# A change to a kernel

A Trainium2 kernel in raw Bass. Each change is traced through the code before it is run; then its result is given, and at the end why.

## The inputs

From the reference program:

~~~python
D_MODEL = 1024
BATCH = 1
SEQ = 512
DEPTH = 1
CHUNK = 64
N_HEADS_A = 4
HEAD_DIM_A = 64
WIDTH_A = N_HEADS_A * 2 * HEAD_DIM_A
Q_BLOCK = 128
N_HEADS_B = 8
HEAD_DIM_B = 64
WIDTH_B = N_HEADS_B * HEAD_DIM_B
N_PREV_CHUNKS = 8
REL_CLIP = 128
IN_COLS = 3 * WIDTH_A + 3 * WIDTH_B + 2 * D_MODEL
N_EXPERTS = 32
TOP_K = 4
D_FF = 1024
SWIGLU_ALPHA = 1.702
SWIGLU_LIMIT = 7.0
EXPERT_BLOCK = 128
DEEPNORM_ALPHA = (2 * DEPTH) ** 0.25
DEEPNORM_BETA = (8 * DEPTH) ** -0.25
LN_EPS = 1e-5
HEAD_DIM = D_MODEL // 16
NSA_HEADS = 6
NSA_KV_GROUPS = 2
NSA_HPG = NSA_HEADS // NSA_KV_GROUPS
CMP_BLOCK = 32
CMP_STRIDE = 16
CMP_HIDDEN = 2 * HEAD_DIM
SLC_BLOCK = 64
SLC_TOPN = 16
WINDOW = 512
NSA_QBLOCK = 64
FORCE_BONUS = 1000.0
NEG_BIG = -1e30
LB_FLOOR = 1e-30
SB_HEADS = 4
SB_QBLOCK = 128
HG_HEADS = 6
HG_KDIM = HEAD_DIM
HG_VDIM = HEAD_DIM
HG_CHUNK = 64
NUM_BUCKETS = 32
MAX_DISTANCE = 128
D_NSA = NSA_HEADS * HEAD_DIM
D_KV = NSA_KV_GROUPS * HEAD_DIM
D_SB = SB_HEADS * HEAD_DIM
def setup_inputs(seed=0):
    out = dict(first_inputs(seed))
    for name, value in second_inputs(seed + 1).items():
        if name != "x":
            out[name + "_2"] = value
    return out
def setup_inputs(seed=0):
    import zlib
    import numpy as np
    out = dict(_drawn_inputs(seed))
    spreads = {}
    factors = {'b_gate': 8.0,
     'lambda_q1': 24.477,
     'lambda_k1': 3.869,
     'lambda_q2': 4.906,
     'lambda_k2': 6.718,
     'subln_w': 5.452,
     'rel_bias': 8.0,
     'w_branch_b': 3.459,
     'b_router': 8.0,
     'b_exp_in': 8.0,
     'b_exp_out': 8.0,
     'cmp_pos_2': 8.0,
     'w_ck1_2': 5.547,
     'w_ck2_2': 5.529,
     'hg_norm_w_2': 5.943,
     'rel_bias_2': 5.089,
     'ln_b_2': 2.667}
    for name, (base, spread) in spreads.items():
        noise = np.random.default_rng([zlib.crc32(name.encode()), seed]).standard_normal(out[name].shape)
        drawn = base * np.exp(spread * noise) if base else spread * noise
        out[name] = jnp.asarray(drawn.astype(out[name].dtype))
    for name, factor in factors.items():
        out[name] = (out[name] * factor).astype(out[name].dtype)
    return out
~~~

## The kernel

This version passes the check below. Parts that the changes do not touch are left out, as marked.

~~~python
import math
import concourse.bass as bass
from concourse import mybir
from contextlib import ExitStack
F32 = mybir.dt.float32
BF16 = mybir.dt.bfloat16
F32R = mybir.dt.float32r
I32 = mybir.dt.int32
U32 = mybir.dt.uint32
ALU = mybir.AluOpType
ACT = mybir.ActivationFunctionType
AX = mybir.AxisListType
ds = bass.ds
P = 128
D = 1024
S = 512
NT = S // P
NK = D // P
NEG = -1e30
BEYOND = 3e38
LN_EPS = 1e-5
# ... lines 22 to 24 left out
HD = 64
WA = 512
NE, TOPK, FF = 32, 4, 1024
# ... lines 28 to 33 left out
C_ID, C_GT, C_LT, C_ONE, C_IOTA, C_DIST, C_P, C_END = 0, 128, 256, 384, 512, 640, 1152, 1160
# ... lines 35 to 46 left out
NEAR = 1 << NEAR_LEVELS
# ... lines 48 to 61 left out
    def sb(self, name, shape, dt=F32):
        return self.stack.enter_context(self.nc.sbuf_tensor(f"{self.name}_{name}", shape, dt))
    def overlaid(self, name, shape):
        return overlaid(self.nc, self.stack, f"{self.name}_{name}", shape)
    def sem(self, name):
        if self.spent is None:
            return self.stack.enter_context(self.nc.semaphore(f"{self.name}_{name}"))
        self.spent.append(self.nc.alloc_semaphore(f"{self.name}_{name}"))
        return self.spent[-1]
    def block(self):
        return self.stack.enter_context(self.nc.Block())
# ... lines 73 to 75 left out
        self.done = {n: 0 for n in names}
    def __getitem__(self, name):
        return self.sems[name]
    def counted(self, **counts):
        for name, count in counts.items():
            self.done[name] += count
def statistics(nc, k, i, halves=(0, 1)):
    for c in halves:
        nc.vector.bn_stats(k.stats[:, i, 6 * c:6 * c + 6], k.x[:, i, 512 * c:512 * c + 512])
class Split:
    def __init__(self, hi, lo, whole=None):
        self.hi, self.lo, self.whole = hi, lo, whole
# ... lines 88 to 90 left out
    nc.tensor.matmul(out, lhs.hi, rhs.hi, start=start, stop=False)
    nc.tensor.matmul(out, lhs.hi, rhs.lo, start=False, stop=False)
    return nc.tensor.matmul(out, lhs.lo, rhs.hi, start=False, stop=stop)
# ... lines 94 to 98 left out
NORM_SEMS = ("gain_in", "shift_in", "var_ready", "std_ready", "normed", "transposed", "copied", "hi_copied", "saved")
# ... lines 100 to 107 left out
        self.nc, self.k, self.x, self.mv = nc, k, x, st.sb("mv", [P, NT, 2])
        self.ve, self.std, self.r, self.t = (st.sb(a, [P, NT]) for a in ("ve", "std", "r", "t"))
    def variance(self, dve, a, b):
        for i in range(a, b):
            self.nc.vector.bn_aggr(self.mv[:, i, :], self.k.stats[:, i, :])
        dve.drain()
        return self.nc.vector.tensor_scalar(self.ve[:, a:b], self.mv[:, a:b, 1], LN_EPS, None, ALU.add)
# ... lines 115 to 117 left out
        nc, ve, r, t = self.nc, self.ve[:, a:b], self.r[:, a:b], self.t[:, a:b]
# ... lines 119 to 134 left out
    def scaled(self, i, part=slice(0, D)):
# ... lines 136 to 148 left out
        gain_in, shift_in, var_ready, std_ready, normed, transposed, copied, hi_copied = (k.norm[x] for x in NORM_SEMS[0:8])
        if save is not None:
            saved, saves = k.norm["saved"], k.norm.done["saved"]
        block = st.block()
        @block.sync
        def _(sp):
            if ahead is not None:
                load_ahead(sp, k, ahead)
            if save is not None:
                for i in range(NT):
                    sp.wait_ge(normed, n * NT + i + 1)
                    sp.dma_start(save[i * P:(i + 1) * P, :], x[:, i, :]).then_inc(saved, 16)
                sp.wait_ge(saved, saves + 16 * NT)
            if following:
                sp.wait_ge(normed, (n + 1) * NT)
                load_norm(sp, k, *following)
        @block.vector
        def _(dve):
            if done < NT:
                rows.variance(dve, done, NT).then_inc(var_ready, 1)
                dve.wait_ge(std_ready, stds + 1)
                rows.inverse(dve, done, NT)
            if done == 0:
                dve.wait_ge(gain_in, 16 * n + 16)
                dve.wait_ge(shift_in, 16 * n + 16)
            for i in range(done, NT):
                rows.row(dve, i).then_inc(normed, 1)
            if x_t is not None:
                for c in range(NK):
                    dve.wait_ge(hi_copied, n * NK + c + 1)
                    split_lower(nc.vector, k.bank[c % 4][:, :], x_t.hi[:, c, :], x_t.lo[:, c, :]).then_inc(copied, 1)
        @block.scalar
        def _(act):
            if done < NT:
                act.wait_ge(var_ready, stds + 1)
                rows.deviation(done, NT).then_inc(std_ready, 1)
            if x_t is not None:
                for c in range(NK):
                    act.wait_ge(transposed, n * NK + c + 1)
                    nc.scalar.copy(x_t.hi[:, c, :], k.bank[c % 4][:, :]).then_inc(hi_copied, 1)
        if x_t is not None:
            @block.tensor
            def _(pe):
                for c in range(NK):
                    if c >= 4:
                        pe.wait_ge(copied, n * NK + c - 3)
                    for i in range(NT):
                        if c == 0:
                            pe.wait_ge(normed, n * NT + i + 1)
                        last = nc.tensor.transpose(k.bank[c % 4][:, i * P:(i + 1) * P],
                                                   x[:, i, c * P:(c + 1) * P], k.ident)
                    last.then_inc(transposed, 1)
    k.norm.counted(normed=NT, std_ready=1, saved=16 * NT if save is not None else 0)
# ... lines 202 to 205 left out
COLUMN_SEMS = ("rows_landed", "cols_ps", "cols_ready", "scaled", "taken", "hi", "lo", "late_hi", "late_lo")
# ... lines 207 to 216 left out
        rows_in, cols, full = st.sb("norm_rows", [2 * NK, P]), st.sb("norm_cols", [P, 2 * NK]), st.sb("full", [P, 3, S])
        offset = st.sb("offset", [P, NT])
# ... lines 219 to 222 left out
        rows_landed, cols_ps, cols_ready, scaled, taken, v_hi, v_lo, unit_hi, unit_lo = (
            k.columns[a] for a in COLUMN_SEMS)
        v_ps, next_hi = st.sem("v_ps"), st.sem("next_hi")
        norm = RowNorm(nc, k, st, k.x)
        gain_in, shift_in, var_ready, std_ready, normed, transposed, copied, hi_copied = (
            k.norm[n] for n in NORM_SEMS[0:8])
        block = st.block()
# ... lines 230 to 399 left out
    k.norm.counted(normed=NT, std_ready=1)
    k.columns.counted(rows_landed=32, cols_ps=1, cols_ready=1, scaled=NT + 1, taken=NK, hi=4, lo=4, late_hi=2, late_lo=2)
# ... lines 402 to 409 left out
NORM_LAG, TURN_LAG, VALUE_LAG, RING = 1, 2, 3, 4
TURNED, WEIGHED, PROJECTED, FIRST_PROJECTED = (4, 5), 6, 7, (7, 2)
class Pairs:
    def __init__(self, units, items, mixed=False):
        self.units, self.items, self.per_unit, self.mixed = units, items, len(items), mixed
# ... lines 415 to 429 left out
    b.update((name, k.attention[name]) for name in ATTENTION_SEMS)
# ... lines 431 to 484 left out
                    last = nc.tensor.matmul(to[:, it["cols"]], pt[:, 0, j * P:(j + 1) * P], it["v"](u, 0, j),
                                            start=j == 0, stop=j == len(blocks) - 1)
# ... lines 487 to 489 left out
                        last = nc.tensor.matmul(to[HD * m:HD * m + HD, it["cols"]], it["v"](u, m, j),
                                                pt[0:rows, m, cols], start=it["first"] and j == 0,
                                                stop=it["last"] and j == it["weighs"][-1][0])
# ... lines 493 to 512 left out
                nc.vector.tensor_tensor(e, pair_scores(k, t, keys), it["bias"](u), ALU.add)
# ... lines 514 to 540 left out
                    nc.vector.tensor_tensor(l[:, 1:2], l[:, 1:2], it["scale"](u, 1), ALU.mult)
# ... lines 542 to 604 left out
        block = st.block()
        @block.vector
        def _(dve):
            dve.wait_ge(k.band_table_in, 16)
            nc.vector.memset(table[0:HD, :, S - HD:S], NEG)
def wait_carrier(engine, carrier):
    engine.tensor_tensor(carrier[:, 0:1], carrier[:, 1:2], carrier[:, 1:2], ALU.add)
UNIT_SEMS = ("w0_in", "w1_in", "w_hi", "w_split", "projected", "evacuated", "v_hi", "v_lo", "v_ps", "v_sb")
# ... lines 613 to 624 left out
        done = 0 if first is None else 1
# ... lines 626 to 637 left out
        w0_in, w1_in, w_hi, w_split, projected, evacuated, v_hi, v_lo, v_ps, v_sb = (k.units[x] for x in UNIT_SEMS)
# ... lines 639 to 650 left out
        block = st.block()
# ... lines 652 to 654 left out
        def _(sp):
            for u in range(split, units):
                if beside is not None and u == 2:
                    following(sp)
                if u == 1 and len(v_rows):
                    sp.wait_ge(v_ps, vp0 + len(v_rows))
                if u >= 2:
                    sp.wait_ge(projected, projected0 + (u - 1) * projections)
                for dma in load(sp, u, raw[u % 2]):
                    dma.then_inc(w_in[u % 2], 16)
            if following is not None and beside is None:
                sp.wait_ge(projected, projected0 + units * projections)
                following(sp)
        @block.gpsimd
        def _(pool):
            for u in range(split, units):
                for n in range(projections):
                    pool.wait_ge(w_hi, split0 + u * projections + n + 1)
                    split_lower(nc.gpsimd, raw[u % 2][:, n, :, :], upper[u % 2][:, n, :, :],
                                lower[u % 2][:, n, :, :]).then_inc(w_split, 1)
# ... lines 675 to 787 left out
    k.attention.counted(scored=items.n, out_copied=2 * units)
    k.units.counted(w0_in=loads * ((units + 1) // 2 - done), w1_in=loads * (units // 2 - (split - done)),
                    w_split=(units - split) * projections, projected=(units - done) * projections, evacuated=2 * units,
                    v_hi=NT if early else 0, v_ps=len(v_rows), v_sb=len(v_rows))
def attention_item(i, keys, q, kt, bias, v, scale, first=True, last=True):
# ... lines 793 to 797 left out
def first_attention_stage(nc, name, k, w, first_q, first_k, bias, scale, copy_out, upper_out=None, mixed=False,
                          following=None, projected_values=False, first=None, opened=False, prepare=None):
# ... lines 800 to 816 left out
        heads_stage(nc, name, k, load, 2, Pairs(4, items, mixed), v, q, copy_out, upper_out, keys=kt,
                    following=following, projected_values=projected_values, first=first, opened=opened, prepare=prepare)
HEADS_SEMS = ("ready", "transposed", "sum_ready", "std_ready", "weight_in", "weight_ready", "tile_out")
# ... lines 820 to 825 left out
        ready, transposed, sum_ready, std_ready, weight_in, weight_ready, tile_out = (
            k.heads[x] for x in HEADS_SEMS)
# ... lines 828 to 840 left out
        block = st.block()
        @block.sync
        def _(sp):
            if heads:
                with nc.allow_non_contiguous_dma(reason="a column of weights"):
                    sp.dma_start(wcol[:, :], weight).then_inc(weight_in, 16)
            if ahead is not None:
                ahead(sp)
# ... lines 849 to 936 left out
    k.heads.counted(transposed=tiles, ready=1 if heads else 0)
# ... lines 938 to 954 left out
        w_hi, w_lo, first_lo = st.sem("w_hi"), st.sem("w_lo"), st.sem("first_lo")
# ... lines 956 to 958 left out
        block = st.block()
# ... lines 960 to 979 left out
        def _(pool):
            def split(p, f):
                for n, part in enumerate((GATES, BRANCHES)):
                    pool.wait_ge(w_hi, f * 2 + n + 2)
                    split_lower(nc.gpsimd, raw[p][:, part, :], upper[p][:, part, :], w[p].lo[:, part, :])\
                        .then_inc(w_lo, 1)
            split(1, 1)
            with pool.Fori(1, NK // 2) as q:
                for p in range(2):
                    split(p, q * 2 + p)
# ... lines 990 to 1088 left out
OUTPUT_SEMS = ("w0_in", "w1_in", "w0_hi", "m_hi", "m_lo", "w_hi", "w_lo", "product", "added")
# ... lines 1090 to 1102 left out
    o, norm, stds = k.output.done["w0_in"], k.norm.done["normed"] // NT, k.norm.done["std_ready"]
    with Stage(nc, name) as st:
        rows = RowNorm(nc, k, st, x)
        gain_in, shift_in, var_ready, std_ready, normed = (k.norm[n] for n in NORM_SEMS[0:5])
# ... lines 1107 to 1113 left out
        _, w1_in, _, m_hi, m_lo, w_hi, w_lo, product, added = (k.output[n] for n in OUTPUT_SEMS)
        block = st.block()
        @block.sync
        def _(sp):
            sp.dma_start(raw1[:, :, :], column_tiles(w_dram, 512, 512)).then_inc(w1_in, 16)
            if also is not None:
                also(sp)
            if save is not None:
                for i in range(READY):
                    sp.wait_ge(normed, norm * NT + i + 1)
                    sp.dma_start(save[i * P:(i + 1) * P, :], x[:, i, :]).then_inc(saved, 16)
                for c, part in enumerate(LAST_PARTS):
                    sp.wait_ge(normed, norm * NT + READY + c + 1)
                    sp.dma_start(save[READY * P:S, part], x[:, READY, part]).then_inc(saved, 16)
                sp.wait_ge(saved, saves + 16 * NT + 16)
        @block.scalar
        def _(act):
            for t in range(split, NK):
                if z is not None:
                    nc.scalar.activation(sg[:, t - split, :], gate_bank(k, t), ACT.Sigmoid).then_inc(z.sg, 1)
            for t in range(split, NK):
                if z is not None:
                    act.wait_ge(z.gated, t + 1)
                nc.scalar.copy(m.hi[:, t, :], m_t[:, t, :]).then_inc(m_hi, 1)
            act.wait_ge(w1_in, 16 * o + 16)
            for t in range(NK):
                nc.scalar.copy(w[1].hi[:, t, :], raw1[:, t, :]).then_inc(w_hi, 1)
            for i in range(groups):
                act.wait_ge(var_ready, stds + i + 1)
                rows.deviation(i, i + 1).then_inc(std_ready, 1)
# ... lines 1144 to 1200 left out
    k.output.counted(w0_in=1)
    k.norm.counted(std_ready=READY)
PIECES, INNER = 12, 8
LOADED, SPLIT = 8, 4
SUM_BANKS = (0, 1, 2, 3), (6, 7, 4, 5)
# ... lines 1206 to 1209 left out
def route_stage(nc, k, A, r):
    n0, t0, v0 = k.norm.done["normed"] // NT, k.norm.done["std_ready"], k.norm.done["saved"]
    with Stage(nc, "route", k.spent) as st:
# ... lines 1213 to 1231 left out
        before = st.sb("before", [P, MAX_BLOCKS, NE], BF16)
        rest, places, isnone = (st.sb(n, [P, MAX_BLOCKS]) for n in ("rest", "places", "isnone"))
        total, weighted = st.sb("total", [P, 2], I32), st.sb("weighted", [P, NT, TOPK, NE])
# ... lines 1235 to 1237 left out
        gain_in, shift_in, var_ready, std_ready, normed, transposed, copied, hi_copied, saved = (
# ... lines 1239 to 1245 left out
        block = st.block()
# ... lines 1247 to 1269 left out
        def _(pool):
            nc.gpsimd.iota(token_no[:, :], pattern=[[P, NT], [0, TOPK]], base=1,
                           channel_multiplier=1).then_inc(token_no_ready, 1)
            pool.wait_ge(weights_ready, 1)
            nc.gpsimd.tensor_tensor(weighted[:, :, :, :], pick[:, :, :, :],
                                    r.weight[:, :, :].unsqueeze(3).to_broadcast([P, NT, TOPK, NE]), ALU.mult)
            pool.drain()
            for c in range(1, TOPK):
                nc.gpsimd.tensor_tensor(weighted[:, :, 0, :], weighted[:, :, 0, :], weighted[:, :, c, :], ALU.add)
                pool.drain()
            nc.gpsimd.tensor_copy(r.share[:, :, :, :], weighted[:, :, 0:1, :].to_broadcast([P, NT, 3, NE]))
# ... lines 1281 to 1327 left out
        def _(act):
# ... lines 1329 to 1343 left out
            for i in range(NT):
                last = nc.scalar.activation(r.weight[:, i, :], top[:, i, 0:TOPK], ACT.Exp, bias=nmax[:, i:i + 1],
                                            accum_out=wsum[:, i:i + 1])
# ... lines 1347 to 1471 left out
    k.norm.counted(normed=NT, std_ready=1, saved=16 * NT)
    k.split.counted(lo_ready=1, hi_ready=1)
def experts_stage(nc, k, A, r):
    with Stage(nc, "moe", k.spent) as st:
        ring, lower, piece_in = r.ring, r.lower, r.piece_in
# ... lines 1477 to 1481 left out
        second_hi, second_lo = (k.x_parts.lo[:, 4 + 2 * n:6 + 2 * n, :].rearrange("p a (b t) -> p (a b) t", t=P)
# ... lines 1483 to 1486 left out
        y, row_f, onehot = r.y, st.sb("row_f", [P, 1]), k.x_parts.hi[:, 2, :]
        r.mixed_in = [st.sem(f"mixed{i}_in") for i in range(NT)]
        used, hi_ready, lo_ready = st.sem("used"), st.sem("hi_ready"), st.sem("lo_ready")
        x_ps, x_hi_ready, x_lo_ready, sel_ready = (st.sem(n) for n in ("x_ps", "x_hi_ready", "x_lo_ready", "sel_ready"))
        g_ready, u_ready, sg_ready, a_ready = (st.sem(n) for n in ("g_ready", "u_ready", "sg_ready", "a_ready"))
# ... lines 1492 to 1499 stand in the diff
        w2 = A["w_in_2"][0]
        def close_lower(engine, h):
            part = slice(2 * h, 2 * h + 2)
            split_lower(engine, k.ahead[:, part, :], r.up[:, part, :], k.ahead_lower[:, part, :])
        def at(q, p, scale, offset=0):
            return scale * p + offset if q is None else q * (2 * scale) + (scale * (2 + p) + offset)
# ... lines 1506 to 1513 left out
        def each_pair(eng, iteration, last, before=None):
# ... lines 1515 to 1530 left out
        def _(sp):
            def expert(j):
                return sp.value_load(r.expert_i[0:1, ds(j, 1)], min_val=0, max_val=NE - 1)
            def load(e, s, n, h):
                sp.wait_ge(used, n + 1)
                sp.dma_start(ring[s][:, :, :], weight_piece(A, e, h)).then_inc(piece_in[s], 16)
# ... lines 1537 to 1545 left out
            def last(rest):
# ... lines 1547 to 1554 left out
                        .then_inc(r.close_in[h], 16)
                    sp.dma_start(k.ahead[:, part, 3 * P:4 * P], column_tiles(w2, KW2)[:, part, :]).then_inc(r.close_in[h], 16)
# ... lines 1557 to 1562 stand in the diff
            def gather(p, j):
                nc.gpsimd.tensor_copy(tok[:, p:p + 1], r.token[:, ds(j, 1)])
# ... lines 1565 to 1568 left out
            def scatter(j, evacuated, done):
                pool.wait_ge(y_sb, evacuated)
                nc.gpsimd.tensor_copy(dst[:, :], r.row[:, ds(j, 1)])
# ... lines 1572 to 1576 left out
                pool.sem_inc(y_free, 1)
# ... lines 1578 to 1582 left out
            def before():
                for p in range(2):
                    nc.gpsimd.indirect_dma_start(
                        out=rows_in[p][:, :], out_offset=None, in_=k.h1[:, :],
# ... lines 1587 to 1594 stand in the diff
        def _(pe):
            def transpose_rows(p, loads):
# ... lines 1597 to 1603 left out
            def add_bias(p, bank):
                for c in range(2):
                    cols = 512 * (bank + c)
                    nc.tensor.matmul(k.bank[bank + c][:, :], sel[p][:, :], r.bias[:, cols:cols + 512],
                                     start=True, stop=False)
            def products(n, s, h, bank, hi, lo, biased=True, halves=(0, 1), counted=True):
                u, pair = h % SPLIT, h % 4
                pe.wait_ge(lo_ready, n + 1)
                for t in range(2):
                    f = 2 * pair + t
                    for c in halves:
                        to, cols = k.bank[bank + c][:, :], slice(512 * c, 512 * c + 512)
# ... lines 1616 to 1621 left out
            def transpose_half(half, ready):
                pe.wait_ge(a_ready, ready)
# ... lines 1624 to 1654 left out
            def last_products(rest, n, halves, counted=False):
                return products(rest * PIECES + (LAST + n), slot(0, 0, n), INNER + n, 4, a_hi, a_lo, biased=False,
                                halves=halves, counted=counted)
# ... lines 1658 to 1660 left out
            def row_product(i, c):
                to, hot, half = k.bank[SUM_BANKS[c][i]][:, :], onehot[:, i * P:(i + 1) * P], slice(512 * c, 512 * c + 512)
                nc.tensor.matmul(to, hot, r.y_lower[:, half], start=False, stop=False)
                return nc.tensor.matmul(to, hot, y_rest[:, half], start=False, stop=True)
            def last(rest):
# ... lines 1666 to 1683 left out
                pe.wait_ge(sums_ready, 3)
                for i in range(NT):
                    row_product(i, 0).then_inc(summed, 1)
                pe.wait_ge(sums_ready, 4)
# ... lines 1688 to 1694 stand in the diff
                    last_share = nc.tensor.transpose(k.bank[4][0:96, i * P:(i + 1) * P],
                                                     r.share[:, i, :, :].rearrange("p g e -> p (g e)"), k.ident)
# ... lines 1697 to 1701 left out
        def _(act):
            def tokens_hi(ready, hi=x_hi):
                for half in range(2):
                    act.wait_ge(x_ps, ready + half)
                    nc.scalar.copy(hi[:, 4 * half:4 * half + 4, :], k.bank[6 + half][:, :]).then_inc(x_hi_ready, 1)
            def output(done, free, j):
                act.wait_ge(used, done)
                act.wait_ge(y_free, free)
                for c in range(2):
                    nc.scalar.activation(y[:, 512 * c:512 * c + 512], k.bank[4 + c][:, :], ACT.Copy,
                                         scale=r.slot_weight[:, ds(j, 1)]).then_inc(y_sb, 1)
            def activations_hi(half, ready):
                act.wait_ge(a_ps, ready)
                nc.scalar.copy(a_hi[:, 4 * half:4 * half + 4, :], k.bank[6 + half][:, :]).then_inc(a_hi_ready, 1)
            def upper_part(s, h, loads, free):
# ... lines 1717 to 1719 left out
                nc.scalar.copy(upper[h % SPLIT][:, :, :], ring[s][:, :, :]).then_inc(hi_ready, 1)
            def gate_sigmoids(done, free):
# ... lines 1722 to 1724 left out
                for half in range(2):
                    nc.scalar.activation(sg2[half][:, :], k.bank[half][:, :], ACT.Sigmoid, scale=SWI).then_inc(sg_ready, 1)
# ... lines 1727 to 1747 left out
            def last(rest):
# ... lines 1749 to 1754 left out
                for h in range(4):
                    if h % 2 == 0:
# ... lines 1757 to 1767 stand in the diff
            def tokens_lo(ready, hi=x_hi, lo=x_lo):
                for half in range(2):
                    part = slice(4 * half, 4 * half + 4)
                    dve.wait_ge(x_hi_ready, ready + half)
                    nc.vector.tensor_tensor(lo[:, part, :].rearrange("p t n -> p (t n)"), k.bank[6 + half][:, :],
                                            hi[:, part, :].bitcast(F32).rearrange("p t n -> p (t n)"),
                                            ALU.subtract).then_inc(x_lo_ready, 1)
            def before():
                dve.drain().then_inc(y_free, 1)
            def select(j, p):
                nc.vector.tensor_scalar(sel[p][:, :], k.const[0:96, C_P + 1:C_P + 2].to_broadcast([96, P]),
                                        r.expert[0:96, ds(j, 1)], None, ALU.is_equal).then_inc(sel_ready, 1)
            def gated(half, ready):
                dve.wait_ge(sg_ready, ready)
# ... lines 1782 to 1790 left out
            def activations_lo(half, ready):
                part = slice(4 * half, 4 * half + 4)
                dve.wait_ge(a_hi_ready, ready)
                nc.vector.tensor_tensor(a_lo[:, part, :].rearrange("p t n -> p (t n)"), k.bank[6 + half][:, :],
                                        a_hi[:, part, :].bitcast(F32).rearrange("p t n -> p (t n)"),
                                        ALU.subtract).then_inc(a_lo_ready, 1)
# ... lines 1797 to 1800 left out
            def iteration(q, p):
# ... lines 1802 to 1828 left out
                if first:
# ... lines 1830 to 1832 left out
                    split_lower(nc.vector, k.bank[4][LOWER_SHARE, :], share_t[LOWER_SHARE, :], share_t[LOWER_SHARE, :])\
                        .then_inc(sums_ready, 1)
            def last(rest):
# ... lines 1836 to 1839 left out
                for half in range(2):
                    activations_lo(half, rest * 2 + 3 + half)
# ... lines 1842 to 1848 stand in the diff
                                                   row_f[:, 0:1], float(-P * i), ALU.subtract, ALU.is_equal)
                done.then_inc(sums_ready, 1)
                def output_rest(c):
                    half = slice(512 * c, 512 * c + 512)
                    dve.wait_ge(y_sb, rest * 2 + (3 + c))
# ... lines 1854 to 1872 stand in the diff
    m, t0 = k.norm.done["normed"] // NT, k.norm.done["std_ready"]
    h0, l0, c0, p0, q0 = (k.split.done[a] for a in ("hi_ready", "lo_ready", "copied", "projected", "w_in"))
    d0, e0 = k.heads.done["ready"], k.heads.done["transposed"]
    u0, u1 = k.units.done["w0_in"] + 96, k.units.done["w1_in"] + 32
    with Stage(nc, "combine", k.spent) as st:
# ... lines 1878 to 1881 left out
        full, offset = st.sb("full", [P, 3, S]), st.sb("offset", [P, NT])
        rows_in, cols = st.sb("norm_rows", [2 * NK, P]), st.sb("norm_cols", [P, 2 * NK])
        nat_in, nat_lo = st.sem("nat_in"), st.sem("nat_lo")
        rows_landed, cols_ps, cols_ready, scaled, taken, _, _, nat_hi, _ = (k.columns[a] for a in COLUMN_SEMS)
        rows0, ps0, ready0, scaled0, taken0, _, _, nat0, _ = (k.columns.done[a] for a in COLUMN_SEMS)
        w1 = [st.sb(f"w1{a}", [P, 16, P]) for a in range(2)]
        src = [r.ring[2][:, a, :].rearrange("p (g t) -> p g t", g=2) for a in range(2)]
        blk = [r.ring[3][:, a, 0:32 * N_CMP].rearrange("p (l g n) -> p l g n", l=16, g=2) for a in range(2)]
# ... lines 1890 to 1895 left out
        hid_ps, arg_ready, tanh_ready, hid_ready, cmp_ps, blocks = (
            k.heads[a] for a in ("ready", "sum_ready", "std_ready", "weight_ready", "transposed", "tile_out"))
# ... lines 1898 to 1906 stand in the diff
            sp.dma_start(nat[:, :, P:NW], column_tiles(w2, VW2, Z2 - VW2)).then_inc(nat_in, 16)
# ... lines 1908 to 1913 left out
            with nc.allow_non_contiguous_dma(reason="positions by feature"):
# ... lines 1915 to 1920 stand in the diff
            skewed = bass.AP(k.z_t5_handle, P - 1, [[6 * 1024 - 1, P], [1024, 6], [1, BW]])
# ... lines 1922 to 1929 stand in the diff
                for i in range(NT):
                    last = nc.tensor.transpose(k.bank[CLOSE_TURNED[c % 4]][:, i * P:(i + 1) * P],
# ... lines 1932 to 1945 stand in the diff
                if f in (1, 3):
# ... lines 1947 to 1950 left out
            for i in range(NT):
                for f in range(NK):
                    last = split_product(nc, k.bank[4 + i][:, 0:NW], k.x_parts[:, f, i * P:(i + 1) * P], w_nat[:, f, :],
# ... lines 1954 to 1964 left out
            for f in range(NK):
                split_product(nc, k.bank[FIRST_BANK][:, :], q_w[:, f, :], k.x_parts[:, f, :], f == 0, f == NK - 1)
            pe.wait_ge(hid_ready, d0 + 1)
            for g in range(2):
                nc.tensor.matmul(k.bank[0][HD * g:HD * g + HD, 0:N_CMP], wc2[0][:, :],
                                 act_h[:, g * N_CMP:(g + 1) * N_CMP], start=True, stop=True)
                last = nc.tensor.matmul(k.bank[1][0:N_CMP, HD * g:HD * g + HD],
# ... lines 1972 to 1987 stand in the diff
            act.wait_ge(nat_in, 32)
# ... lines 1989 to 2004 left out
            for i in range(NT):
# ... lines 2006 to 2027 stand in the diff
                    dve.wait_ge(transposed, m * NK + t + 1)
                    if t >= 3:
                        dve.wait_ge(copied, m * NK + t - 2)
                    nc.vector.tensor_scalar(full[:, t % 3, :], k.bank[CLOSE_TURNED[t % 4]][:, :], cols[:, t:t + 1],
                                            cols[:, NK + t:NK + t + 1], ALU.mult, ALU.add).then_inc(taken, 1)
                c = t - 1
                if c >= 0:
                    dve.wait_ge(hi_copied, m * NK + c + 1)
                    split_lower(nc.vector, full[:, c % 3, :], k.x_parts.hi[:, c, :], k.x_parts.lo[:, c, :])\
# ... lines 2037 to 2041 left out
            def rescale(i):
                nc.vector.tensor_tensor(x[:, i, :], x[:, i, :], k.gain[:, :], ALU.mult)
                dve.drain()
                nc.vector.tensor_tensor(x[:, i, :], x[:, i, :], k.shift[:, :], ALU.add).then_inc(scaled, 1)
# ... lines 2046 to 2073 left out
            dve.drain()
            nc.vector.tensor_tensor(act_h[:, :], th[:, :], hid[:, :], ALU.mult).then_inc(hid_ready, 1)
# ... lines 2076 to 2081 stand in the diff
    k.heads.counted(ready=1, transposed=1)
def nsa_attention_stage(nc, k, A, n, out, following, beside):
# ... lines 2084 to 2129 left out
def stick_breaking_stage(nc, k, A, out_t, up_qk):
# ... lines 2131 to 2136 left out
    with Stage(nc, "sb") as st:
# ... lines 2138 to 2141 left out
        v, beyond = st.sb("v", [P, NT, 256]), st.sb("beyond", [P, P])
# ... lines 2143 to 2149 left out
        block = st.block()
# ... lines 2151 to 2159 left out
        def _(sp):
            sp.dma_start(raw_v[:, :, :], column_tiles(w2, SBV, 256)).then_inc(w_in, 16)
            sp.wait_ge(projected, p0 + 4)
            load_ahead(sp, k, column_tiles(w2, HGF, HG_W))
        @block.tensor
        def _(pe):
# ... lines 2166 to 2197 left out
            def weigh(s):
                pe.wait_ge(a_exp, s + 1)
                rows, cols = slice(HD * (s % 2), HD * (s % 2) + HD), slice(HD * s, HD * s + HD)
# ... lines 2201 to 2233 left out
        def _(act):
            def evacuate(m, bank):
                n = PROJECTIONS[m]
                act.wait_ge(projected, p0 + m + 1)
                nc.scalar.activation(qk[:, n, :], k.bank[bank][:, :], ACT.Copy,
                                     scale=HD ** -0.5 if n < 2 else 1.0).then_inc(qk_sb, 1)
# ... lines 2240 to 2316 left out
    k.split.counted(hi_ready=1, lo_ready=1, projected=6, w_in=16, copied=4)
# ... lines 2318 to 2320 left out
def hgrn_gates_stage(nc, k, A, h, z):
    w2, ahead_loads = A["w_in_2"][0], k.ahead_loads
    h0, l0, p0, w0, c0 = (k.split.done[x] for x in ("hi_ready", "lo_ready", "projected", "w_in", "copied"))
    with Stage(nc, "hgates") as st:
# ... lines 2325 to 2336 left out
        block = st.block()
        @block.sync
        def _(sp):
            sp.dma_start(raws[1], column_tiles(w2, HGQ, HG_W)).then_inc(q_in, 16)
            sp.wait_ge(projected, p0 + HG_UNITS)
            sp.dma_start(raws[2], column_tiles(w2, HGI, HG_W)).then_inc(v_in, 16)
            sp.wait_ge(projected, p0 + 2 * HG_UNITS + NT)
            sp.dma_start(k.ahead[:, :, 0:3 * P], column_tiles(w2, Z_FIRST[0], 3 * P)).then_inc(z.loaded[0], 16)
            sp.dma_start(k.ahead[:, :, 3 * P:4 * P], column_tiles(w2, Z_FIRST[3])).then_inc(z.loaded[1], 16)
# ... lines 2346 to 2370 left out
        def _(act):
            act.wait_ge(k.ahead_in, ahead_loads)
            for u in range(HG_UNITS):
                cols = slice(u * P, u * P + P)
# ... lines 2375 to 2446 left out
    k.split.counted(hi_ready=HG_UNITS + 2, lo_ready=HG_UNITS + 2, projected=2 * HG_UNITS + NT, w_in=16, copied=HG_UNITS)
# ... lines 2448 to 2496 left out
        def _(sp):
            for f in range(Z_BETWEEN, Z_EARLY):
                sp.wait_ge(z_ps, f - 3)
                sp.dma_start(z.raw[f], column_tiles(A["w_in_2"][0], Z_FIRST[f])).then_inc(z.loaded[f - 2], 16)
            sp.wait_ge(arg_ready, N)
            for f in range(Z_EARLY, NK):
                sp.dma_start(rest_tile(z.raw_rest, f), column_tiles(A["w_in_2"][0], Z_FIRST[f])).then_inc(z.loaded[4], 16)
        @block.gpsimd
        def _(pool):
            nc.gpsimd.memset(near[:, :], 0.0).then_inc(zeroed, 1)
            nc.gpsimd.memset(carried[:, :, :, :], 0.0)
            nc.gpsimd.memset(att[:, :, :], 0.0).then_inc(zeroed, 1)
# ... lines 2509 to 2747 left out
def hgrn_norm_stage(nc, k, A, z, o, m_t, m_lower):
# ... lines 2749 to 2751 left out
    with Stage(nc, "hgt") as st:
        sq, sums, std = st.sb("sq", [P, NT, HG_W]), st.sb("sums", [P, NT * HEADS]), st.sb("std", [P, NT * HEADS])
        wcol, sg = st.sb("wcol", [P, TILES]), st.sb("sg", [P, S])
        sum_ready, std_ready, weight_in, ready, transposed = (
# ... lines 2756 to 2759 left out
        def _(sp):
            with nc.allow_non_contiguous_dma(reason="a column of weights"):
                sp.dma_start(wcol[:, :], weight).then_inc(weight_in, 16)
            load_ahead(sp, k, column_tiles(A["w_out_2"][0], 0, 512))
# ... lines 2764 to 2779 left out
        def _(act):
            nc.scalar.copy(z.upper[1][:, :, :], rest_tile(z.raw_rest, Z_EARLY + 1)).then_inc(z.hi, 1)
            act.wait_ge(sum_ready, n + 1)
            nc.scalar.activation(std[:, :], sums[:, :], ACT.Sqrt).then_inc(std_ready, 1)
            nc.scalar.activation(sg[:, :], gate_bank(k, Z_BETWEEN), ACT.Sigmoid).then_inc(z.sg, 1)
            act.wait_ge(weight_in, 16 * n + 16)
            for c in range(TILES):
                act.wait_ge(transposed, t0 + c + 1)
                nc.scalar.activation(m_t[:, NK - TILES + c, :], k.bank[c][:, :], ACT.Copy, scale=wcol[:, c:c + 1])
            act.wait_ge(z.gated, Z_BETWEEN + 1)
            nc.scalar.copy(z.m_upper[:, Z_BETWEEN, :], m_t[:, Z_BETWEEN, :]).then_inc(z.m_hi, 1)
            output_upper(nc, act, k)
# ... lines 2792 to 2820 left out
class Kernel:
    pass
COMPRESSED = (("table", (6, BW)), ("ks_t", (S,)), ("kw_t", (S,)), ("vs", (NT, P)), ("vw", (NT, P)), ("vc", (P,)),
              ("kc_t", (N_CMP,)), ("gates", (NT, 18)), ("cmp_bias", (6, NT * N_CMP)))
BEYOND_SIZE = 12544 - 4096
def compressed_keys(space):
    n, at, parts = Kernel(), 0, []
    for _, shape in COMPRESSED:
        size = shape[0] * (shape[1] if len(shape) == 2 else 1)
        part = space[:, at:at + size]
        parts.append(part if len(shape) == 1 else part.rearrange("p (a b) -> p a b", a=shape[0]))
        at += size
    assert at <= BEYOND_SIZE
    n.table, n.ks_t, n.kw_t, n.vs, n.vw, n.vc, n.kc_t, n.gates, n.cmp_bias = parts
    return n
def program(nc, A, out):
    k = Kernel()
    k.spent = []
    with ExitStack() as stack:
        def sb(name, shape, dt=F32):
            return stack.enter_context(nc.sbuf_tensor(name, shape, dt))
# ... lines 2842 to 2864 left out
        k.mixed = nc.dram_tensor("mixed", (S + P, D), F32, kind="Internal").ap()
# ... lines 2866 to 2926 left out
        beyond, beyond_lower = overlaid(nc, keys, "beyond", [P, BEYOND_SIZE])
        with ExitStack() as moe:
# ... lines 2929 to 2938 left out
            (r.y, r.y_lower), r.onehot = overlaid(nc, moe, "y", [P, D]), rsb("onehot", [P, 512])
            rsb("spacing", [P, 112])
            r.ring, r.lower = ([
                x[:, 4 * s:4 * s + 4, :].rearrange("p (a b) t -> p a (b t)", a=2) for x in (first, second) for s in range(2)]
                + [third[:, 2 * FF * s:2 * FF * s + 2 * FF].rearrange("p (a b) -> p a b", a=2) for s in range(LOADED - 4)]
                for first, second, third in ((m_t, above, beyond), (m_lower, above_lower, beyond_lower)))
            r.mixed = lambda i: r.ring[2 + i // 2][:, i % 2, :]
            r.piece_in = [moe.enter_context(nc.semaphore(f"piece{s}_in")) for s in range(LOADED)]
# ... lines 2947 to 2955 stand in the diff
            def msb(name, shape, dt=F32):
                return mixer.enter_context(nc.sbuf_tensor(name, shape, dt))
# ... lines 2958 to 2970 left out
            z.hi, z.lo, z.ps, z.sg, z.gated, z.m_hi = (mixer.enter_context(nc.semaphore(f"z_{x}")) for x in (
# ... lines 2972 to 3030 left out
~~~

## The check

Each version is built for the chip and then run in the instruction-level simulator with its race detector on. The run must end, and the outputs must be finite and agree with the reference within bounds. A version can fail by a data race, a semaphore race, a deadlock, NaN or inf, wrong values, a read of memory that it has not written, or a refusal by the build. The simulator fills memory that was never written with NaN and refuses most reads of bytes that still belong to an earlier tile.

## Change 1, to the kernel above

~~~diff
--- before.py
+++ after.py
@@ -1492,8 +1492,9 @@
         a_ps, a_hi_ready, a_lo_ready = (st.sem(n) for n in ("a_ps", "a_hi_ready", "a_lo_ready"))
         y_sb, y_free, stored = st.sem("y_sb"), st.sem("y_free"), st.sem("stored")
         share_ps, sums_ready, y_half, summed = (st.sem(n) for n in ("share_ps", "sums_ready", "y_half", "summed"))
+        r.sums_ready, r.summed = sums_ready, summed
         r.close_in, w_hi = [st.sem(f"close{h}_in") for h in range(2)], k.columns["hi"]
-        hi0, last_weight, y_rest = k.columns.done["hi"], st.sb("last_weight", [P, 1]), k.x_parts.hi[:, 0:2, :].rearrange(
+        hi0, last_weight, y_rest = k.columns.done["hi"], st.sb("last_weight", [P, 2]), k.x_parts.hi[:, 0:2, :].rearrange(
             "p a b -> p (a b)")
         share_t, LOWER_SHARE = k.x_parts.lo[0:96, 0, :], slice(2 * NE, 3 * NE)
         block = st.block()
@@ -1557,6 +1558,7 @@
                 sp.wait_ge(y_free, rest + 2)
                 for i in range(NT):
                     sp.dma_start(r.mixed(i), k.mixed[i * P:(i + 1) * P, :]).then_inc(r.mixed_in[i], 16)
+                r.closing.sync(sp)
             each_pair(sp, iteration, last)
         @block.gpsimd
         def _(pool):
@@ -1587,8 +1589,11 @@
                         in_offset=bass.IndirectOffsetOnAxis(ap=r.token[:, p:p + 1], axis=0)).then_inc(rows_sem[p], 16)
                 pool.wait_ge(k.row_stored, 32 + 16 * NT)
             def last(rest):
-                pool.wait_ge(w_hi, hi0 + 4)
-                close_lower(nc.gpsimd, 3)
+                for h in (2, 3):
+                    pool.wait_ge(w_hi, hi0 + h + 1)
+                    close_lower(nc.gpsimd, h)
+                    pool.drain()
+                pool.sem_inc(r.closing.late_split, 1)
             each_pair(pool, iteration, last, before)
             pool.drain()
         @block.tensor
@@ -1688,7 +1693,8 @@
                 for i in range(NT):
                     if i >= 2:
                         share_product(i, 1)
-                    row_product(i, 1)
+                    row_product(i, 1).then_inc(summed, 1)
+                r.closing.tensor(pe)
             def first():
                 keep_busy(nc, k, 5, (512,) * 4)
                 for i in range(NT):
@@ -1757,11 +1763,13 @@
                         act.wait_ge(r.close_in[h // 2], 32)
                     part = slice(2 * h, 2 * h + 2)
                     nc.scalar.copy(r.up[:, part, :], k.ahead[:, part, :]).then_inc(w_hi, 1)
+                nc.scalar.activation(last_weight[:, 1:2], k.const[:, C_ONE:C_ONE + 1], ACT.Sqrt)
                 act.wait_ge(y_free, rest + 2)
                 for c in range(2):
                     act.wait_ge(y_half, c + 1)
                     nc.scalar.activation(r.y_lower[:, 512 * c:512 * c + 512], k.bank[4 + c][:, :], ACT.Copy,
                                          scale=r.slot_weight[:, ds(rest + 1, 1)]).then_inc(y_sb, 1)
+                r.closing.scalar(act)
             each_pair(act, iteration, last)
         @block.vector
         def _(dve):
@@ -1842,7 +1850,7 @@
                 for n in range(1, 4):
                     lower_part(rest * PIECES + LAST + n, slot(0, 0, n), n)
                 nc.vector.tensor_copy(row_f[:, :], r.row[:, ds(rest + 1, 1)])
-                nc.vector.tensor_copy(last_weight[:, :], r.slot_weight[:, ds(rest + 1, 1)])
+                nc.vector.tensor_copy(last_weight[:, 0:1], r.slot_weight[:, ds(rest + 1, 1)])
                 dve.drain()
                 for i in range(NT):
                     done = nc.vector.tensor_scalar(onehot[:, i * P:(i + 1) * P], k.const[:, C_IOTA:C_IOTA + P],
@@ -1854,19 +1862,14 @@
                     nc.vector.scalar_tensor_tensor(out=y_rest[:, half], in0=k.bank[4 + c][:, :], scalar=last_weight[:, 0:1],
                                                    in1=r.y_lower[:, half].bitcast(F32), op0=ALU.mult, op1=ALU.subtract)\
                         .then_inc(sums_ready, 1)
-                for h in range(3):
+                for h in range(2):
                     dve.wait_ge(w_hi, hi0 + h + 1)
                     close_lower(nc.vector, h)
-                    if h == 1:
-                        output_rest(0)
-                output_rest(1)
-                for i in range(NT):
-                    dve.wait_ge(r.mixed_in[i], 16)
-                    dve.wait_ge(summed, i + 1)
-                    nc.vector.tensor_tensor(k.x[:, i, 0:512], r.mixed(i)[:, 0:512], k.bank[SUM_BANKS[0][i]][:, :], ALU.add)
+                    output_rest(h)
+                r.closing.vector(dve)
             each_pair(dve, iteration, last, before)
 CLOSE_TURNED, CLOSE_COLS = (4, 5, 6, 7), 1
-def closing_stage(nc, k, A, r, n, x):
+def closing_programs(nc, k, A, r, n, x):
     w2 = A["w_in_2"][0]
     NW = P + (Z2 - VW2)
     NH = 4 * N_CMP
@@ -1898,9 +1901,14 @@
         norm = RowNorm(nc, k, st, x)
         gain_in, shift_in, var_ready, std_ready, normed, transposed, copied, hi_copied = (
             k.norm[a] for a in NORM_SEMS[0:8])
-        block = st.block()
-        @block.sync
-        def _(sp):
+        left_sum, row_sum, gap, minus_mean = (st.sb(a, [P, NT]) for a in ("left_sum", "row_sum", "gap", "minus_mean"))
+        squares = st.sb("squares", [P, 2, NT])
+        squared, squared0 = k.columns["lo"], k.columns.done["lo"]
+        left_normed, left0 = k.columns["late_lo"], k.columns.done["late_lo"]
+        late_split = st.sem("late_split")
+        halves = slice(0, 512), slice(512, D)
+        def sync(sp):
+            sp.wait_ge(r.sums_ready, 4)
             for a, v in enumerate((A["ln2_g"][0], A["ln2_b"][0])):
                 sp.dma_start(rows_in[NK * a:NK * a + NK, :], v.rearrange("(c p) -> c p", p=P)).then_inc(rows_landed, 16)
             sp.dma_start(nat[:, :, 0:P], column_tiles(w2, VS2)).then_inc(nat_in, 16)
@@ -1915,6 +1923,7 @@
                 for a in range(2):
                     sp.dma_start(pos[HD * a:HD * a + HD, :],
                                  A["cmp_pos_2"][0][16 * a:16 * a + 16, :].rearrange("l d -> d l")).then_inc(c1_in[0], 16)
+            sp.wait_ge(squared, squared0 + 2 * NT)
             for g in range(2):
                 sp.dma_start(q_raw[:, :, HD * g:HD * g + HD], column_tiles(w2, Q2 + 192 * g, HD)).then_inc(q_in, 16)
             sp.wait_ge(k.t5_stored, 16)
@@ -1922,8 +1931,7 @@
             sp.dma_start(n.table, skewed).then_inc(table_in, 16)
             sp.wait_ge(scaled, scaled0 + NT + 1)
             load_norm(sp, k, A["ln_g_2"][0], A["ln_b_2"][0])
-        @block.tensor
-        def _(pe):
+        def tensor(pe):
             def turn(c):
                 if c >= 4:
                     pe.wait_ge(taken, taken0 + c - 3)
@@ -1932,14 +1940,18 @@
                                                x[:, i, c * P:(c + 1) * P], k.ident)
                 last.then_inc(transposed, 1)
             pe.wait_ge(rows_landed, rows0 + 32)
+            pe.wait_ge(r.sums_ready, 4 + NT)
             nc.tensor.transpose(k.bank[CLOSE_COLS][:, 0:2 * NK], rows_in[:, :], k.ident[0:2 * NK, 0:2 * NK])\
                 .then_inc(cols_ps, 1)
             pe.wait_ge(var_ready, t0 + 1)
             keep_busy(nc, k, 3, (512, 512))
-            pe.wait_ge(normed, (m + 1) * NT)
+            pe.wait_ge(left_normed, left0 + NT)
             for c in range(4):
                 turn(c)
+            pe.wait_ge(normed, (m + 1) * NT)
             for f in range(NK):
+                if f == 4:
+                    pe.wait_ge(late_split, 1)
                 pe.wait_ge(copied, m * NK + f + 1)
                 for c in range(4):
                     last = split_product(nc, k.bank[c][:, :], w[c][:, f, :], k.x_parts[:, f, :], f == 0, f == NK - 1)
@@ -1972,16 +1984,24 @@
                                         act_h[:, (2 + g) * N_CMP:(3 + g) * N_CMP], wc2[1][:, :],
                                         start=True, stop=True)
             last.then_inc(cmp_ps, 1)
-        @block.scalar
-        def _(act):
-            act.wait_ge(cols_ps, ps0 + 1)
-            nc.scalar.copy(cols[:, :], k.bank[CLOSE_COLS][:, 0:2 * NK]).then_inc(cols_ready, 1)
+        def scalar(act):
+            def squares_of(h, i, ready):
+                act.wait_ge(r.sums_ready, ready)
+                nc.scalar.activation(r.y[:, halves[h]], x[:, i, halves[h]], ACT.Square, scale=-512.0,
+                                     bias=left_sum[:, i:i + 1], accum_out=squares[:, h, i:i + 1]).then_inc(squared, 1)
+            for h in range(2):
+                for i in range(NT):
+                    squares_of(h, i, 4 + NT * h + i + 1)
+                if h == 0:
+                    act.wait_ge(cols_ps, ps0 + 1)
+                    nc.scalar.copy(cols[:, :], k.bank[CLOSE_COLS][:, 0:2 * NK]).then_inc(cols_ready, 1)
             act.wait_ge(var_ready, t0 + 1)
             norm.deviation(0, NT).then_inc(std_ready, 1)
             act.wait_ge(scaled, scaled0 + 1)
-            for i in (1, 3):
-                nc.scalar.activation(x[:, i, :], x[:, i, :], ACT.Identity, scale=norm.r[:, i:i + 1],
-                                     bias=offset[:, i:i + 1]).then_inc(normed, 1)
+            for half, done in zip(halves, (left_normed, normed)):
+                for i in (1, 3):
+                    nc.scalar.activation(x[:, i, half], x[:, i, half], ACT.Identity, scale=norm.r[:, i:i + 1],
+                                         bias=offset[:, i:i + 1]).then_inc(done, 1)
             for c in range(NK):
                 act.wait_ge(taken, taken0 + c + 1)
                 nc.scalar.copy(k.x_parts.hi[:, c, :], full[:, c % 3, :]).then_inc(hi_copied, 1)
@@ -2006,22 +2026,37 @@
                 nc.scalar.activation(n.gates[:, i, :], k.bank[4 + i][:, 2 * P:NW], ACT.Sigmoid)
             act.wait_ge(arg_ready, d0 + 1)
             nc.scalar.activation(th[:, :], arg[:, :], ACT.Tanh, scale=0.7978845608028654).then_inc(tanh_ready, 1)
-        @block.vector
-        def _(dve):
+        def vector(dve):
+            def add_rows(h, i, start, total):
+                dve.wait_ge(r.summed, NT * h + i + 1)
+                nc.vector.tensor_tensor_reduce(x[:, i, halves[h]], r.mixed(i)[:, halves[h]], k.bank[SUM_BANKS[h][i]][:, :],
+                                               1.0, start, ALU.add, ALU.add, total[:, i:i + 1]).then_inc(r.sums_ready, 1)
             for i in range(NT):
-                nc.vector.tensor_tensor(x[:, i, 512:D], r.mixed(i)[:, 512:D], k.bank[SUM_BANKS[1][i]][:, :], ALU.add)
-                statistics(nc, k, i, (0,))
-                dve.drain()
-                statistics(nc, k, i, (1,))
-            dve.drain()
-            norm.variance(dve, 0, NT).then_inc(var_ready, 1)
+                dve.wait_ge(r.mixed_in[i], 16)
+                add_rows(0, i, 0.0, left_sum)
+            dve.drain()
+            for i in range(NT):
+                add_rows(1, i, left_sum[:, i:i + 1], row_sum)
+            dve.drain()
+            nc.vector.scalar_tensor_tensor(out=gap[:, :], in0=left_sum[:, :], scalar=-2.0, in1=row_sum[:, :],
+                                           op0=ALU.mult, op1=ALU.add)
+            nc.vector.tensor_scalar(minus_mean[:, :], row_sum[:, :], -1.0 / D, None, ALU.mult)
+            dve.drain()
+            nc.vector.tensor_tensor(gap[:, :], gap[:, :], gap[:, :], ALU.mult)
+            dve.drain()
+            nc.vector.tensor_scalar(gap[:, :], gap[:, :], 1.0 / D ** 2, -LN_EPS, ALU.mult, ALU.add)
+            dve.wait_ge(squared, squared0 + 2 * NT)
+            nc.vector.tensor_tensor(norm.ve[:, :], squares[:, 0, :], squares[:, 1, :], ALU.add)
+            dve.drain()
+            nc.vector.scalar_tensor_tensor(out=norm.ve[:, :], in0=norm.ve[:, :], scalar=1.0 / (512.0 ** 2 * D), in1=gap[:, :],
+                                           op0=ALU.mult, op1=ALU.subtract).then_inc(var_ready, 1)
             dve.wait_ge(std_ready, t0 + 1)
             norm.inverse(dve, 0, NT)
-            nc.vector.scalar_tensor_tensor(out=offset[:, :], in0=norm.mv[:, :, 0], scalar=-1.0, in1=norm.r[:, :],
-                                           op0=ALU.mult, op1=ALU.mult).then_inc(scaled, 1)
-            for i in (0, 2):
-                nc.vector.tensor_scalar(x[:, i, :], x[:, i, :], norm.mv[:, i, 0:1], norm.r[:, i:i + 1],
-                                        ALU.subtract, ALU.mult).then_inc(normed, 1)
+            nc.vector.tensor_tensor(offset[:, :], minus_mean[:, :], norm.r[:, :], ALU.mult).then_inc(scaled, 1)
+            for half, done in zip(halves, (left_normed, normed)):
+                for i in (0, 2):
+                    nc.vector.tensor_scalar(x[:, i, half], x[:, i, half], minus_mean[:, i:i + 1], norm.r[:, i:i + 1],
+                                            ALU.add, ALU.mult).then_inc(done, 1)
             dve.wait_ge(cols_ready, ready0 + 1)
             for t in range(NK + 1):
                 if t < NK:
@@ -2076,6 +2111,10 @@
             dve.wait_ge(cmp_ps, e0 + 1)
             nc.vector.tensor_copy(n.kc_t[:, :], k.bank[0][:, 0:N_CMP])
             nc.vector.tensor_copy(n.vc[0:N_CMP, :], k.bank[1][0:N_CMP, 0:P])
+    r.closing = Kernel()
+    r.closing.sync, r.closing.tensor, r.closing.scalar, r.closing.vector = sync, tensor, scalar, vector
+    r.closing.late_split = late_split
+    k.columns.counted(lo=2 * NT, late_lo=NT)
     k.norm.counted(normed=NT, std_ready=1)
     k.split.counted(hi_ready=1, lo_ready=1, copied=4, projected=NT + 1, w_in=32)
     k.units.counted(w0_in=96, w1_in=32)
@@ -2947,9 +2986,9 @@
             r.rows_in = [k.ahead[:, 2 * p:2 * p + 2, :].rearrange("p a b -> p (a b)") for p in range(2)]
             r.rows_sem = [moe.enter_context(nc.semaphore(f"rows{p}_in")) for p in range(2)]
             route_stage(nc, k, A, r)
+            n = compressed_keys(beyond)
+            closing_programs(nc, k, A, r, n, k.x)
             experts_stage(nc, k, A, r)
-            n = compressed_keys(beyond)
-            closing_stage(nc, k, A, r, n, k.x)
         free_semaphores(nc, k.spent)
         w2 = A["w_in_2"][0]
         with mixer:
~~~

### Trace

1. Hunks in order.
- `r.sums_ready, r.summed` exported; `last_weight` grows to [P, 2].
- SP `last` ends in `r.closing.sync(sp)`.
- Pool `last` splits pieces 2 and 3 of `k.ahead`, then increments `late_split`.
- PE: `row_product(i, 1)` now increments `summed`; `r.closing.tensor(pe)` follows.
- ACT: a Sqrt into `last_weight[:, 1:2]`, then `r.closing.scalar(act)`.
- DVE: `last_weight[:, 0:1]`; two `close_lower` calls; the additions into `k.x` leave; `r.closing.vector(dve)`.
- `closing_stage` becomes `closing_programs`: no block, new `left_sum`, `row_sum`, `gap`, `minus_mean`, `squares`; `squared` is `k.columns["lo"]`, `left_normed` is `k.columns["late_lo"]`.
- sync: waits for `r.sums_ready` 4 and for `squared`.
- tensor: waits for `sums_ready` 4 + NT, `left_normed`, `normed`, `late_split`.
- scalar: `squares_of` writes `r.y` and `squares`; normalisation goes by halves.
- vector: `add_rows`, and the variance from sums.
- Program: `closing_programs` is called before `experts_stage`.

2. Names and trace order. `r.closing.late_split` is read while `experts_stage` is traced. It is set at the end of `closing_programs`, which now runs first. `r.sums_ready` and `r.summed` are set in `experts_stage` before its programs and are read only inside the closures. Both names exist when used.

3. Do `sums_ready` counts agree? The share split and the onehot give 1 and 2, `output_rest(0)` gives 3 and `output_rest(1)` gives 4, as the PE waits for 3 and 4 confirm. `add_rows(0, i)` then raises it to 5, 6, 7, 8 and `add_rows(1, i)` to 9 through 12. `squares_of(h, i, 4 + NT * h + i + 1)` waits for 5..8 and 9..12. Each wait matches its own addition.

4. Do `summed` counts agree? `row_product(i, 0)` gives 1..4 and `row_product(i, 1)` gives 5..8. `dve.wait_ge(r.summed, NT * h + i + 1)` waits for 1..4, then 5..8. TensorE matmuls complete in program order by the Trainium skill's TensorE page, so each count proves the bank complete. `mixed_in[i]` is waited for in the first loop, and the second loop follows on the same queue.

5. Banks. The column transpose writes bank 1, which `add_rows(0, 1)` reads, because `SUM_BANKS[0]` is 0, 1, 2, 3. `pe.wait_ge(r.sums_ready, 4 + NT)` is 8, after all four left reads. `keep_busy` on bank 3 comes after that too. `turn(0..3)` writes banks 4 to 7, read by `add_rows(1, i)`; `left_normed` comes after those reads. No bank is met early.

6. Stage space. `with Stage(nc, "combine", k.spent) as st:` ends before `experts_stage` opens its own, so local tensors of the two may share bytes, now without a block boundary. SP starts its loads at `sums_ready` 4, after `output_rest(1)`, the last printed reader of `last_weight`. The `last_products` feeding banks 4 and 5 precede that. The lines that place `nat`, `w` and most expert locals are left out, so no overlap is asserted.

7. Arithmetic. `left_sum` is 512·m1. ACT forms (left_sum − 512x)², which is 512²(x − m1)², in both halves. `gap` is row_sum − 2·left_sum, and gap/D is mean − m1. Hence `ve` = Σ(x − m1)²/D − (gap/D)² + LN_EPS, since the subtracted term holds −LN_EPS. `minus_mean` is −row_sum/D and `offset` is minus_mean·r. The formula gives the variance plus epsilon.

8. Operands. `tensor_tensor_reduce` takes one SBUF and one PSUM tensor, within the one-PSUM-input rule, and writes [P, 1] fp32. Its start for h = 1 is `left_sum[:, i:i + 1]`, written before a `dve.drain()`. The variance chain has a drain between dependent operations, and the `squared` wait guards `squares`.

9. The scratch output of `squares_of`: `out` is `r.y[:, halves[h]]`. Who else uses those bytes? `(r.y, r.y_lower), r.onehot = overlaid(nc, moe, "y", [P, D])` makes a pair from one shape. The same builder gives `beyond, beyond_lower`, and ACT waits for `y_free` before writing `r.y_lower`, just as `output` does before writing `y`. So both names cover one buffer.

10. Readers of `r.y_lower`: `row_product(i, c)` has `nc.tensor.matmul(to, hot, r.y_lower[:, half], start=False, stop=False)`. Every i reads the same half c, with only the onehot columns changing. So `row_product(0, 0)` through `row_product(3, 0)` all read columns 0:512.

11. First trip, h = 0, i = 0. ACT waits for `sums_ready` 5. That comes from `add_rows(0, 0)`, which waited for `mixed_in[0]` and `summed` 1. `summed` 1 is the completion of `row_product(0, 0)` only. ACT may then overwrite `r.y[:, 0:512]` while `row_product(1, 0)`, `(2, 0)` and `(3, 0)` are yet to read it.

12. Does another chain close this? ACT's earlier `y_half` waits concern banks 4 and 5 before the value 4, and `y_sb` flows from ACT to DVE. PE signals for those banks precede its `pe.wait_ge(sums_ready, 3)`, because DVE's `output_rest` needs them. DVE's value 4 needs nothing from the row products. `mixed_in` comes from SP after `y_free`, which Pool increments. None carries `summed` 4 to ACT. Only time helps: DVE has `close_lower(1)` and `output_rest(1)` to do first, but the skill's architecture page says engines run independently and synchronise only through semaphores.

13. Middle and last trips. `squares_of(0, 2)` waits for 7, proving only `summed` 3, so `row_product(3, 0)` remains open. For h = 1, `squares_of(1, 0)` waits for 9, proving `summed` 5. At `summed` 5 PE still owes `row_product(1, 1)`, then `share_product(2, 1)`, `row_product(2, 1)`, `share_product(3, 1)` and `row_product(3, 1)`, all reading `r.y_lower[:, 512:1024]`. But ACT's wait for `cols_ps` before the h = 1 squares orders these, since PE's column transpose follows them.

14. Remaining places. `late_split` is incremented after a Pool drain, and PE waits for it at f = 4, matching `ahead` pieces 2 and 3 that hold tiles 4 to 7. `left_normed` and `normed` each reach four: two from ACT, two from DVE. ACT's normalisation of `x` comes after `scaled`, after its own squares. The SP wait for `squared` 8 protects what the query load covers. No circular wait appears: DVE's adds need PE's row products, which need only values 3 and 4.

15. Weighing. Counts, banks and formulas agree. The fault is the scratch write: ACT overwrites the left half of `r.y` after one row product while three more read the same bytes through `r.y_lower`. On likely timing the values survive, so a race report between ACT's write and TensorE's read is the forecast; the remaining doubt is whether the detector demands an ordering or sees only overlap in time.

Verdict before the run: it fails with a data race (chance of passing: 27 in 100).

### Result

The version failed with a data race.

~~~text
RaceCondition: Single-core race (core 0)
WRITE(y) without proper synchronization with prior op READ(y_lower_3211) which is PE instruction #7118, but this WRITE is only synchronized with PE instructions through #7113.
Prior Instruction I-5085 :  PE Matmult out=[dt.float32@bank_set+1536:[[4096, 128], [1, 512]]] in=[dt.float32r@y_lower_3211_set:[[1024, 128], [1, 512]], dt.float32r@x_hi_set+1408:[[4096, 128], [1, 128]]] start_tensor_calc=False stop_tensor_calc=False tile_size=(128, 128) tile_position=(0, 0) 
Current Instruction I-5773 : ACT Activation wait:S[moe_sums_ready]>=5 out=[dt.float32@y_set:[[1024, 128], [1, 512]], dt.float32@combine_squares_set:[[8, 128], [1, 1]]] in=[dt.float32@xs_set:[[4096, 128], [1, 512]], dt.float32@combine_left_sum_set:[[4, 128], [1, 1]], -512, 0] func=ActivationFunctionType.Square  update:S[columns_lo]++1
~~~

## Trying a fix

Steps 11 and 13 found this: the waiting write I-5773, at `moe_sums_ready` 5, is the first `squares_of`, and I-5085 (PE #7118, beyond the covered #7113) reads the same `y_lower` columns. A repair must give ACT the half's last `summed` count, 4 or 8.

~~~diff
--- before.py
+++ after.py
@@ -1991,4 +1991,5 @@
                                      bias=left_sum[:, i:i + 1], accum_out=squares[:, h, i:i + 1]).then_inc(squared, 1)
             for h in range(2):
+                act.wait_ge(r.summed, NT * h + NT)
                 for i in range(NT):
                     squares_of(h, i, 4 + NT * h + i + 1)
~~~

`summed` 4 proves `row_product(3, 0)` complete and `summed` 8 proves `row_product(3, 1)` complete, so each half of `r.y` is overwritten only after its four readers. PE needs no square to reach either count, so no circular wait appears, and no count changes. The remaining risk is a second fault behind the first, most likely SP loads from `sums_ready` 4 into expert locals whose placement is left out. Chance of passing: 73 in 100.

The patched version failed with a data race.

~~~text
RaceCondition: Single-core race (core 0)
WRITE(y) without proper synchronization with prior op WRITE(y) which is Activation instruction #915, but this WRITE is only synchronized with Activation instructions through #914.
Prior Instruction I-5774 : ACT Activation wait:S[moe_sums_ready]>=5 out=[dt.float32@y_set:[[1024, 128], [1, 512]], dt.float32@combine_squares_set:[[8, 128], [1, 1]]] in=[dt.float32@xs_set:[[4096, 128], [1, 512]], dt.float32@combine_left_sum_set:[[4, 128], [1, 1]], -512, 0] func=ActivationFunctionType.Square  update:S[columns_lo]++1
Current Instruction I-5776 : ACT Activation wait:S[moe_sums_ready]>=6 out=[dt.float32@y_set:[[1024, 128], [1, 512]], dt.float32@combine_squares_set+1:[[8, 128], [1, 1]]] in=[dt.float32@xs_set+1024:[[4096, 128], [1, 512]], dt.float32@combine_left_sum_set+1:[[4, 128], [1, 1]], -512, 0] func=ActivationFunctionType.Square  update:S[columns_lo]++1
~~~

### A second try, on top of the first

The first fault is gone: the first square, now I-5774, writes `r.y` without a report against PE. The first patch fell short, because another fault of the same scratch output shows. I-5774 and I-5776 are `squares_of(0, 0)` and `squares_of(0, 1)`, both ACT writes of `y_set` columns 0:512. I-5776 waits for `sums_ready` 6, which DVE raises from `add_rows(0, 1)`; that addition needs PE and `mixed_in`, never a square. So ACT #915 is not proved complete, and #914 is the last one covered. Every following square of a half repeats this. A repair must make each square wait for the one before it. `squared` already counts completions, so square number NT * h + i can wait for `squared0 + NT * h + i`; this needs no new buffer whose placement would rest on left-out lines.

~~~diff
--- before.py
+++ after.py
@@ -1988,4 +1988,5 @@
             def squares_of(h, i, ready):
                 act.wait_ge(r.sums_ready, ready)
+                act.wait_ge(squared, squared0 + NT * h + i)
                 nc.scalar.activation(r.y[:, halves[h]], x[:, i, halves[h]], ACT.Square, scale=-512.0,
                                      bias=left_sum[:, i:i + 1], accum_out=squares[:, h, i:i + 1]).then_inc(squared, 1)
~~~

The waits run from `squared0` to `squared0 + 7`, each reached by squares already issued on ACT, so none waits for itself and the total stays 2 * NT for SP and DVE. Each scratch write then follows the previous one. The base count must equal the semaphore's value on entry, which the existing waits for `squared0 + 2 * NT` also need. A later race, likely among locals sharing bytes across the two stages, remains possible. Chance of passing: 74 in 100.

The patched version passed the check.

The pass bears out both waits: `summed` removed the race with PE, and the count on `squared` the race among ACT's own writes. The patch cures both and keeps the change; it gives up the left squares' overlap with their half's remaining row products. Each try's "must" is too strong: other output bytes would also do. The first try's four readers of each half are PE's; `output_rest` on DVE reads each half too, and its counts 3 and 4 come before every square. Only the first race could change a value. No printed line reads the squares left in `r.y`, only their sums in `squares`, so the wait on `squared` between squares quiets the check rather than saves a value. The wait of `squares_of(1, 0)` for the fourth square is not needed even for that, since the two halves are different bytes. The patched version was not run on a chip.

## Why change 1 failed

The rule of the first race is the message's: a write needs proof that every earlier read of the same bytes by another engine is complete, under whichever name the bytes go. Of the row products, `summed` 1 proves `row_product(0, 0)` alone. Before the change no squares went to `r.y`: `statistics` on DVE supplied the variance, and a block of its own held that stage.

The second race is of two writes by one engine: ACT's program order did not count as proof of completion. The addition that each square waits for does not depend on the square before it, so that wait is no proof; a count that the squares themselves raise is one.

The Trainium skill's architecture page states that engines run in parallel and synchronise only through semaphores, so a chip could read squares in place of the expert output. How often is not run.

The trace in hindsight. The forecast was right, decided by steps 10 and 11. Step 13 goes too far in saying that the two `share_product` calls also read `r.y_lower`: their body is not printed, and of PE's calls only `row_product` is shown to read it. Step 10's list of readers leaves out `output_rest` on DVE, which every square's wait on `sums_ready` covers. Step 13's right-half case was not reported: ACT's wait for `cols_ps` already orders it, without the patched version's wait for `summed` 8.

The trace missed the second fault. Step 3 matches each square with its own addition, and step 14 orders the squares before ACT's normalisation, but no step asks what orders one square's scratch write after the last.

Recounted, `sums_ready` 5 to 8 and 9 to 12, `summed` 1 to 8 and `squared` 8 all hold. The first message settles step 9's inference that `y` and `y_lower` are one buffer, and step 15's doubt whether the detector demands an ordering. Step 6 rested on left-out placement, and step 14's "protects what the query load covers" was a guess.

To carry over. When a buffer is reused as scratch output, list its readers under every overlaid name and on every engine, and check that the waits cover all of them, not only the first of a loop that rereads the same bytes. Then check what orders the scratch writes among themselves, even on one engine.
